# A change to a kernel

A Trainium2 kernel in raw Bass. Each change is traced through the code before it is run; then its result is given, and at the end why.

## The inputs

From the reference program:

~~~python
D_MODEL = 1024
BATCH = 1
SEQ = 256
DEPTH = 2
CHUNK = 64
Q_BLOCK = 128
NORM_EPS = 1e-6
RWKV_HEADS = 8
RWKV_HEAD_DIM = 64
RWKV_WIDTH = RWKV_HEADS * RWKV_HEAD_DIM
DECAY_LORA = 64
ICLR_LORA = 64
GATE_LORA = 128
DECAY_SCALE = math.exp(-0.5)
LNX_EPS = 64e-5
MLA_HEADS = 8
Q_LORA = 384
KV_LORA = 256
QK_NOPE = 64
QK_ROPE = 32
V_HEAD = 64
ROPE_THETA = 10000.0
D_FF = 2816
N_EXPERTS = 8
TOP_K = 2
D_FF_EXPERT = 3584
N_DENSE = (DEPTH + 1) // 2
N_MOE = DEPTH // 2
SHIFT_SIZES = (RWKV_WIDTH, RWKV_WIDTH, RWKV_WIDTH, DECAY_LORA, ICLR_LORA, GATE_LORA)
REST_SIZES = (Q_LORA, KV_LORA, QK_ROPE, D_MODEL, D_MODEL)
SHIFT_WIDTH = sum(SHIFT_SIZES)
IN_WIDTH = SHIFT_WIDTH + sum(REST_SIZES)
HEAD_DIM = 64
A_HEADS = 8
IDX_HEADS = 4
IDX_DIM = 64
TOPK_MAX = 256
B_HEADS = 4
B_VDIM = 2 * HEAD_DIM
D_A = A_HEADS * HEAD_DIM
D_B = B_HEADS * B_VDIM
FFN_HIDDEN = -(-8 * D_MODEL // (3 * 256)) * 256
EPS = 1e-6
DENSE_Q_BLOCK = 128
SPARSE_Q_BLOCK = 32
POS_OFFSET_MAX = 4096
def setup_inputs(seed=0):
    out = dict(first_inputs(seed))
    for name, value in second_inputs(seed + 1).items():
        if name != "x":
            out[name + "_2"] = value
    return out
def setup_inputs(seed=0):
    import zlib
    import numpy as np
    out = dict(_drawn_inputs(seed))
    spreads = {}
    factors = {'a0': 3.275,
     'k_k': 4.222,
     'lnx_g': 3.534,
     'lnx_b': 4.752,
     'q_norm': 7.506,
     'kv_norm': 3.501,
     'router_b': 3.096,
     'a_q_norm_2': 8.0,
     'a_k_norm_2': 8.0,
     'idx_k_norm_2': 3.684,
     'b_q_norm_2': 4.416,
     'b_k_norm_2': 4.991,
     'b_subln_2': 3.488}
    for name, (base, spread) in spreads.items():
        noise = np.random.default_rng([zlib.crc32(name.encode()), seed]).standard_normal(out[name].shape)
        drawn = base * np.exp(spread * noise) if base else spread * noise
        out[name] = __import__('jax').numpy.asarray(drawn.astype(out[name].dtype))
    for name, factor in factors.items():
        out[name] = (out[name] * factor).astype(out[name].dtype)
    return out
~~~

## The kernel

This version passes the check below. Parts that the changes do not touch are left out, as marked.

~~~python
import math
from contextlib import ExitStack
import numpy as np
import concourse.bass as bass
import concourse.mybir as mybir
F32 = mybir.dt.float32
I32 = mybir.dt.int32
ALU = mybir.AluOpType
ACT = mybir.ActivationFunctionType
AX = mybir.AxisListType
P = 128
T = 256
# ... lines 13 to 23 left out
SHIFT_W = SHIFT_M * P
FF = 2816
FF_E = 3584
EXPERTS = 8
FW = 256
SLOTS = 6
NB = 4
MLA_SCALE = 96 ** -0.5
HEAD_SCALE = 64 ** -0.5
K_SEL = 64
NEG = -1.0e30
GONE = -3.0e38
HELD = [4, 3, 2, 2, 1, 1, 1, 1]
NJ = 6
STRIP = 32
NS = NJ * P // STRIP
SPARE, PAIR = 6, 7
STATIC = [(r, m) for r, n in enumerate(HELD) for m in range(n)]
STRIPS = [(None, j) if c == 0 else STATIC[3 * j + c - 1] if 3 * j + c - 1 < len(STATIC) else
          ((None, PAIR), (None, PAIR), (None, SPARE))[3 * j + c - 1 - len(STATIC)]
          for j in range(NJ) for c in range(4)]
COPIED = [s for s, (r, q) in enumerate(STRIPS) if r is None and q >= SPARE]
SLOTS_E = NS * STRIP
NSTAT, NDYN = len(STATIC), NS - len(STATIC)
LATE = NS * STRIP - 3 * STRIP
FE = 512
CHUNKS_E = FF_E // FE
WIDE = 5
WAYS = 512
PHASES = [("g", 0), ("u", 0)] + [(kind, i - (kind == "d")) for i in range(1, CHUNKS_E) for kind in "gdu"] + \
    [("d", CHUNKS_E - 1)]
PIECES = [(kind, i, k) for kind, i in PHASES for k in range(KD)]
UNSEL = 1024.0
TWO_PI = 2 * math.pi
TWO_PI_HI = 6.28125
ROUND = 1.5 * 2 ** 23
# ... lines 60 to 66 stand in the diff
    _at += _w
NCONST = _at
NEAR = CONST["blk"][0]
MOD_NOW = 8
MODS_AT = [3, 2, 3, 2, 2, 3, 2, 3, 2, 2, 0]
V1 = {}
_at = 0
for _n, _w in [("ada_b0", 24), ("ada_b1", 24), ("norm_mix", 8), ("norm_ffn", 8), ("tshift_mu", 14), ("w0", 4),
               ("a0", 4), ("k_k", 4), ("k_a", 4), ("r_k", 4), ("lnx_g", 4), ("lnx_b", 4), ("q_norm", 3),
               ("kv_norm", 2), ("c", 8), ("norm_final", 8)]:
    V1[_n] = _at
    _at += _w
V2 = {}
_at = 0
for _n, _w in [("attn_norm", 8), ("ffn_norm", 8), ("gate_bias", 16), ("a_q_norm", 1), ("a_k_norm", 1),
               ("idx_k_norm", 1), ("b_q_norm", 1), ("b_k_norm", 1), ("b_subln", 1), ("diff_lambda", 4)]:
    V2[_n] = _at
    _at += _w
V2_ROWS = _at
B1_PIECES = [(256 * i, 256, [(0, P, 2 * i), (P, P, 2 * i + 1)]) for i in (6, 2, 3, 0, 1, 4, 5)]
B1_REST = [(1792, 256, [(0, P, 14), (P, P, 15)]), (2048, 256, [(0, P, 16), (P, P, 17)]),
           (2304, 160, [(0, P, 18), (64, 96, 19)])] + \
    [(2464 + 256 * i, 256, [(0, P, 20 + 2 * i), (P, P, 21 + 2 * i)]) for i in range(8)]
FILL_OPS, FILL_HALF, FILL_LEVEL = "RR", ("RMM", "RRMM"), ("MMR", "MMR", "MMR", "MMR", "MM")
FILL_CHUNK, FILL_END = ("R", "RM", "RM"), "RMM"
FILL_ALL = FILL_OPS + "".join(FILL_HALF) + "".join(FILL_LEVEL) + 4 * "".join(FILL_CHUNK) + FILL_END
YA_AT = [[m] for m in range(8)]
GATES_AT = {"B": [[0, 1], [2, 3], [4], [5, 6], [7]], "A": [[8], [9], [10], [11], [12], [13], [14], [15], []]}
B2_PIECES = [(1536, 256, 8), (1792, 68, "idx")] + [(1860 + 256 * i, 256, 11 + 2 * i) for i in range(4)] + \
    [(256 * i, 256, 2 * i) for i in range(4)] + [(at, 256, "nat") for at in (1024, 1280, 2884, 3140)] + \
    [(3396 + 256 * i, 256, "gate") for i in range(8)]
QK_TILES = 19
HN_GROUPS = [(8, 3), (11, 4), (15, 4), (0, 4), (4, 4)]
N_VEC_FIRST, N_VEC = 16, 62
LAM_INIT = [0.8 - 0.6 * math.exp(-0.3 * l) for l in range(2)]
def constants():
    k = np.zeros((P, NCONST), np.float32)
    def put(name, a, rows=slice(0, P)):
        at, w = CONST[name]
        k[rows, at:at + w] = a
    i, j = np.arange(P)[:, None], np.arange(P)[None, :]
    put("ident", i == j)
    put("blk", i // 64 == j // 64)
    ci, cj = i % 64, np.arange(64)[None, :]
    put("eye", ci == cj)
    put("strict", ci < cj)
    put("incl", ci <= cj)
# ... lines 114 to 125 stand in the diff
        r96[64 + n, 80 + n] = 1
    put("rot96", r96)
    q = np.concatenate([i + 0 * j, i + P + 0 * j, i + P + 0 * j], 1)
    kk = np.concatenate([j + 0 * i, j + 0 * i, j + P + 0 * i], 1)
    put("mla", np.where(kk // CHUNK <= q // CHUNK, 0, NEG))
    put("causal", np.where(kk <= q, 0, NEG))
    put("reset", (np.arange(T) % CHUNK != 0)[None, :])
    f = np.zeros((P, 2), np.float32)
# ... lines 134 to 140 stand in the diff
    put("tri", i < j)
    e8 = np.arange(EXPERTS)[None, :]
    put("index", e8 + 0 * i)
    put("again", (np.arange(TT * EXPERTS) % EXPERTS != 0)[None, :] + 0 * i)
    put("row", 1 + np.arange(STRIP)[None, :] + 0 * i)
    put("held", EXPERTS * STRIP * np.array(HELD)[None, :] + 0 * i)
    put("held_rows", STRIP * np.array(HELD)[None, :] + 0 * i)
    put("steps", EXPERTS * STRIP * e8 + 0 * i)
    put("nth_row", STRIP * e8 * (e8 <= SPARE) + 0 * i)
    put("strip_at", np.array([STRIP * m for _, m in STATIC], np.float32)[None, :] + 0 * i)
    return k
class Turns:
    def __init__(self, n):
        self.n, self.pos, self.done, self.per = n, 0, [0] * n, 0
    def next(self):
        b = self.pos % self.n
        self.pos += 1
        k = self.done[b]
        self.done[b] += 1
        return b, k, self.per
    def start(self, per):
        self.pos = -(-self.pos // self.n) * self.n
        self.before, self.per = list(self.done), per
    def end(self, trips):
        assert all(d - b == self.per for d, b in zip(self.done, self.before))
        self.per = 0
        self.done = [b + trips * (d - b) for b, d in zip(self.before, self.done)]
def build(nc, A, out):
    ctx = ExitStack()
    with ctx:
        def sb(name, shape, dt=F32):
            return ctx.enter_context(nc.sbuf_tensor(name, shape, dt))
        def sem(name):
            return ctx.enter_context(nc.semaphore(name))
        ring = sb("ring", [P, SLOTS, 2048])
        x = sb("x", [P, KD, T])
# ... lines 177 to 182 left out
        sh = sb("sh", [P, SHIFT_M, T])
        qa = sb("qa", [P, 6, T])
        sg = sb("sg", [P, 16, T])
        state = sb("state", [P, RJ, 64])
        xrhs = sb("xrhs", [P, 512])
        mod = sb("mod", [P, 24])
        mod_next = sb("mod_next", [P, 24])
        mod_last = sb("mod_last", [P, 24])
        gain = sb("gain", [P, 8])
        ncol = sb("ncol", [P, 12])
        cpad = sb("cpad", [P, KD + 1, 43])
        small = sb("small", [P, 128])
        pc = sb("pc", [P, RJ, NCH])
        iwt = sb("iwt", [P, TT, 4])
        up = sb("up", [P, 2, 512])
        rt = sb("rt", [P, KD * STRIP + 1])
        place_ids = sb("place_ids", [P, 2 * EXPERTS], I32)
        bank = [ctx.enter_context(nc.psum_tensor(f"bank{i}", [P, 512], F32)) for i in range(NB)]
        accum = ctx.enter_context(nc.psum_tensor("accum", [P, KD, T], F32))
        area = [b[:, :] for b in bank] + [accum[:, 2 * i:2 * i + 2, :].rearrange("p j t -> p (j t)") for i in range(4)]
        ring_loaded = [sem(f"ring_loaded{i}") for i in range(SLOTS)]
        ring_used = [sem(f"ring_used{i}") for i in range(SLOTS)]
        filled = [sem(f"filled{i}") for i in range(NB + 4)]
        drained = [sem(f"drained{i}") for i in range(NB + 4)]
        dve_step, act_step = sem("dve_step"), sem("act_step")
        silu_ready = sem("silu_ready")
        acc_full = sem("acc_full")
        angles = sem("angles")
        selected, ids_ready, grouped, weighted = sem("selected"), sem("ids_ready"), sem("grouped"), sem("weighted")
        strips_known = sem("strips_known")
        wide_loaded = [sem(f"wide_loaded{i}") for i in range(WIDE)]
        wide_used = [sem(f"wide_used{i}") for i in range(WIDE)]
        copied = sem("copied")
        consts_in = sem("consts_in")
        cum_ready = sem("cum_ready")
# ... lines 218 to 223 stand in the diff
        level_ready = sem("level_ready")
        logits_ready = sem("logits_ready")
        merged = sem("merged")
        mod_loaded, mod_used = [sem(f"mod_loaded{i}") for i in range(3)], [sem(f"mod_used{i}") for i in range(3)]
        mod_full, mod_summed, mod_copied = sem("mod_full"), sem("mod_summed"), sem("mod_copied")
        c_in, ident_in, cpad_zeroed = sem("c_in"), sem("ident_in"), sem("cpad_zeroed")
        out_stored = sem("out_stored")
        pos_in = sem("pos_in")
        powers_ready = sem("powers_ready")
        probs = sem("probs")
        qnormed = sem("qnormed")
        scaled_h = sem("scaled_h")
        rooted = sem("rooted")
        inverted = sem("inverted")
        roped = sem("roped")
        index_roped = sem("index_roped")
        router_exp = sem("router_exp")
        router_in, router_zeroed = sem("router_in"), sem("router_zeroed")
        rwkv_ops = sem("rwkv_ops")
        scores_max = sem("scores_max")
        shifted = sem("shifted")
        sig_g = sem("sig_g")
        silu_c = sem("silu_c")
        sines = sem("sines")
        gates_open = sem("gates_open")
        squared = sem("squared")
        x_squared, squares_added = sem("x_squared"), sem("squares_added")
        state_ready = sem("state_ready")
        tanh_w = sem("tanh_w")
        up_in = sem("up_in")
        vectors_in, vectors_first = sem("vectors_in"), sem("vectors_first")
        vectors_zeroed = sem("vectors_zeroed")
        x_in = sem("x_in")
        x_ready = sem("x_ready")
        yg_ready = sem("yg_ready")
        ysub = sem("ysub")
        sent, heard, used_banks = {}, {}, {}
        def one(name):
            sent[name] = sent.get(name, 0) + 1
            return 1
# ... lines 264 to 267 left out
            def next_of(name, per=1):
                k = heard[who, name] = heard.get((who, name), 0) + per
                return k
            def read_out(key):
                b, k, per = used_banks[key]
                return drained[b], count(k + 1, per)
            def full(key):
                b, k, per = used_banks[key]
                return filled[b], count(k + 1, per)
# ... lines 277 to 280 left out
        def psum_of(key):
            return area[used_banks[key][0]]
        def reader_of(key):
            return drained[used_banks[key][0]]
# ... lines 285 to 291 left out
        def c(name, lo=0, hi=None):
            a, w = CONST[name]
            return con[:, a + lo:a + (w if hi is None else hi)]
# ... lines 295 to 299 left out
        zeros = cpad[:, 0, 0:1].to_broadcast([P, P])
# ... lines 301 to 372 left out
        qk, qkr = tiles(0, 20), tiles(5, 20)
        avn, bvn = (slot4(i).rearrange("p (a n) -> p a n", a=TT) for i in (10, 11))
        sq2, rs2, rtmp = sh[:, 0:4, :], sh[:, 4:8, :], sh[:, 8:12, :]
# ... lines 376 to 386 left out
        upto, before, base, nth_at, nth_rank = (words(8) for _ in range(5))
# ... lines 388 to 400 left out
        def attention_plan(tag):
            if tag[0] == "mla":
                return sm1, pb1, pT1, oT1, c("mla"), MLA_SCALE, 8, 1
            if tag[0] == "A":
                return sm2, pb2, pT2, oA2, selm, HEAD_SCALE, 8, 1
            return sm2, pb2, pT2, oB2, c("causal"), HEAD_SCALE, 4, 2
        block = ctx.enter_context(nc.Block())
        @block.tensor
        def _(pe):
# ... lines 410 to 424 left out
            def take_beside(key, among=range(4)):
# ... lines 426 to 433 left out
            def take_upper(key):
                return take_beside(key, range(2, 4))
# ... lines 436 to 455 left out
            def sumsq(tag, groups, src=sq, take=take):
                pe.wait_ge(squared, next_of("squared"))
                for g, js in enumerate(groups):
                    t, f = take(tag + (g,))
                    contract(t[:, 0:T], len(js), lambda k: ones[:, :], lambda k: src[:, js[k], :]).then_inc(f, 1)
            def sums(tag, mat, n, src, take=take):
                for g in range(0, n, 2):
                    w = min(2, n - g)
                    t, f = take(tag + (g // 2,))
                    mm(t[:, 0:w * T], mat, src[:, g:g + w, :], last=True).then_inc(f, 1)
# ... lines 466 to 481 left out
            def attention(tag, q_of, k_of, v_of, rows, take_scores, beside=None, first=None):
# ... lines 483 to 489 left out
                def scores_ahead(hd):
                    if tag[0] == "B":
                        scores([2 * hd, 2 * hd + 1])
                    elif tag[0] == "mla":
# ... lines 494 to 531 left out
            def zeroed_columns(key, take=take):
                t, f = take(key)
                mm(t[:, 0:TT], zeros, con[:, 0:TT], True, False, skip=True)
# ... lines 535 to 599 left out
            def project(tag, kt, src, pair=None, parts=None):
                def part(at, k):
# ... lines 602 to 605 left out
                for q in range(D // n):
                    s, w = piece(kt)
                    for m in range(n // P):
                        at = q * (n // P) + m
                        t, f = take(tag + (at,))
                        contract(t[:, 0:T], kt, lambda k: w(k, m * P, m * P + P), lambda k: part(at, k)).then_inc(f, 1)
# ... lines 612 to 668 left out
            def ffn(key, rows, pair):
                n, mods = FF // FW, key == ("ffn", 0)
                for i in range(n):
# ... lines 672 to 676 left out
                    for b in range(0 if i else 4):
                        mm(accum[:, 2 * b:2 * b + 2, :].rearrange("p m t -> p (m t)"), zeros, con[:, 0:512],
# ... lines 679 to 702 left out
            def experts(norm):
# ... lines 704 to 752 left out
                for n, (kind, i, k) in enumerate(PIECES):
# ... lines 754 to 831 left out
            for l in range(2):
# ... lines 833 to 864 left out
                for _, n, ms in B1_PIECES:
                    s, w = piece(8, n)
                    for lo, M, at in ms:
# ... lines 868 to 883 left out
                        elif i == 8:
# ... lines 885 to 887 left out
                            sums(("kk", l), blk, 4, sqk)
# ... lines 889 to 896 left out
                def token_products(a, name, lt, rt_):
                    ts = [take((name, l, a, par)) for par in range(2)]
                    for j in range(RJ):
                        for par, (t, f) in enumerate(ts):
# ... lines 901 to 922 left out
                sums(("bonus", l), blk, 4, bon)
# ... lines 924 to 955 left out
                for ch in range(NCH):
# ... lines 957 to 960 left out
                    for name in ("X", "Y"):
                        ts = [take((name, l, ch, par)) for par in range(2)]
                        for j in range(RJ):
                            for par, (t, f) in enumerate(ts):
# ... lines 965 to 1008 left out
                def turned_query(hd):
                    pe.wait_ge(*read_out(("q", l, hd)))
                    t, f = take(("qrot", l, hd))
                    mm(t[0:96, 0:T], c("rot96")[0:96, :], qraw[0:96, hd, :], last=True).then_inc(f, 1)
                pe.wait_ge(qnormed, next_of("qnormed"))
                t, f = take(("krot", l))
                mm(t[0:96, 0:T], c("rot96")[0:96, :], qa[0:96, 5, :], last=True).then_inc(f, 1)
# ... lines 1016 to 1020 left out
                sums(("ymean", l), blk, 4, yT, take_upper)
                s, w = piece(3, 384)
                for hd in range(4, 8):
                    head_query(hd, w)
                    if hd == 6:
                        pe.wait_ge(squared, next_of("squared"))
                        sums(("yvar", l), blk, 4, ysq, take_upper)
# ... lines 1028 to 1049 left out
                        pe.wait_ge(*read_out(("vn_", l, 1)))
                    return mvn[:, kt, hd * 64:hd * 64 + 64]
                def latent_values():
                    for a in range(TT):
                        t, f = take(("vn_", l, a))
                        contract(t[:, 0:512], 2, lambda k: qa[:, 3 + k, a * P:(a + 1) * P],
                                 lambda k: w(k, 0, 1024).rearrange("p (g e) -> p g e", e=P)[:, :, 64:128]).then_inc(f, 1)
                    release.append(s)
                pe.wait_ge(roped, next_of("roped"))
                pe.wait_ge(*read_out(("kn_", l, 0)))
                def roped_query(u, a):
                    if u == 2 and a == 0:
                        pe.wait_ge(*read_out(("kn_", l, 3)))
                    if u == 4 and a == 0:
                        pe.wait_ge(roped, next_of("roped"))
                    return qrot[0:96, u, a * P:(a + 1) * P]
                attention(("mla", l), roped_query,
                          lambda u, n: krot[0:96, u, 0:n],
                          latent_value,
                          lambda hd: slice(64 * (hd % 2), 64 * (hd % 2) + 64), take_upper, out_tiles, latent_values)
                pe.wait_ge(*read_out(("mla", l, "o", 7)))
                project(("yb", l), 4, oT1)
                project(("wo", l), 8, mrg1, norm_sums(("n2", l), take_upper, True), merged)
                if l == 0:
                    ffn(("ffn", 0), ("n2", 0, "rows"), norm_sums(("n1", 1)))
                else:
                    pe.wait_ge(router_in, next_of("router_in", 32))
                    t, f = take(("logit_parts",))
                    for k in range(KD):
                        r = slice(STRIP * (k % 4), STRIP * (k % 4 + 1))
                        ins = mm(t[r, 0:T], rt[:, k * STRIP:(k + 1) * STRIP], normed_h(k), k < 4, k >= 4, last=True, skip=True)
                    ins.then_inc(f, 1)
                    experts(two_norm_sums())
                pe.wait_ge(x_ready, next_of("x_ready", 4))
            for l in range(2):
                def head_sums(i):
# ... lines 1086 to 1095 stand in the diff
                        t, f = take_beside(("idx", l, hd))
                        r = slice(64 * (hd % 2), 64 * (hd % 2) + 64)
                        mm(t[:, 0:P], qkr[r, 8 + hd // 2, 0:P], qkr[r, 10, 0:P], last=True)
                        mm(t[:, P:3 * P], qkr[r, 8 + hd // 2, P:T], qkr[r, 10, 0:T], last=True).then_inc(f, 1)
# ... lines 1100 to 1125 stand in the diff
                        if m % 2 == 0:
                            held[:] = piece(8, 256)
                        s, w = held
                        t, f = take(("gt", l, m))
                        lo = m % 2 * P
                        contract(t[:, 0:T], KD, lambda k: w(k, lo, lo + P), lambda k: h[:, k, :]).then_inc(f, 1)
                        if m % 2:
                            release.append(s)
                def beside_b(hd):
                    gate_tiles("B", hd)
                def beside_a(hd):
                    gate_tiles("A", hd)
                    if hd == 0:
                        pe.wait_ge(squared, next_of("squared"))
                        sums(("yb2", l), ones[:, :], 4, sq2, take_beside)
                for _, n, kind in B2_PIECES:
                    if kind == "gate":
                        break
                    s, w = piece(8, n)
                    if kind == "nat":
                        for a in range(TT):
                            t, f = take(("nat", l, nat, a))
                            contract(t[:, 0:n], KD, lambda k: h[:, k, a * P:(a + 1) * P],
                                     lambda k: w(k, 0, n)).then_inc(f, 1)
                            if a:
                                release.append(s)
                            between(u)
                            u += 1
                        nat += 1
                    elif kind == "idx":
                        t, f = take(("tr", l, 10))
                        for k in range(KD):
                            for half in range(2):
                                ins = mm(t[64 * half:64 * half + 64, 0:T], w(k, 0, 64), h[:, k, :], k == 0, k == KD - 1,
                                         last=k == KD - 1, skip=True)
                        ins.then_inc(f, 1)
# ... lines 1162 to 1183 left out
                attention(("B", l),
                          lambda u, a: qkr[side(u), 11 + u // 2, a * P:(a + 1) * P],
                          lambda u, n: qkr[side(u), 15 + u // 2, 0:n],
                          lambda hd, kt: bvn[:, kt, hd * P:hd * P + P], lambda hd: slice(0, P), take_beside, beside_b)
                attention(("A", l),
                          lambda u, a: qkr[side(u), u // 2, a * P:(a + 1) * P],
                          lambda u, n: qkr[side(u), 4 + u // 2, 0:n],
                          lambda hd, kt: avn[:, kt, hd * 64:hd * 64 + 64], side, take_beside, beside_a)
# ... lines 1192 to 1195 left out
                project(("wo2", l), 8, mrg2, norm_sums(("m2", l), take_beside, True), merged)
# ... lines 1197 to 1207 left out
        def _(act):
# ... lines 1209 to 1330 left out
            for b, name in enumerate(("positions", "positions_2")):
# ... lines 1332 to 1337 left out
            for l in range(2):
# ... lines 1339 to 1381 left out
                for i, m in enumerate([at for _, _, ms in B1_PIECES for _, _, at in ms]):
# ... lines 1383 to 1477 left out
                attention(("mla", l), latent_values)
# ... lines 1479 to 1504 left out
                    for k in range(KD):
                        t = psum_of(("dynamic", k))
                        act.wait_ge(*full(("dynamic", k)))
                        fn(first_slots(hgT[:, k, :]), t[:, 0:NJ * STRIP].rearrange("p (j i) -> p j i", i=STRIP), ACT.Copy)
                        fn(hgT[:, k, LATE:], t[:, NJ * STRIP:NDYN * STRIP], ACT.Copy).then_inc(reader_of(("dynamic", k)), 1)
                    act.wait_ge(weighted, next_of("weighted"))
                    for kind, i in PHASES:
                        if kind == "g":
                            for j in range(NJ if i else 0):
                                act.wait_ge(*full(("eht", i - 1, j)))
                                fn(hidT(j, 0, FE), psum_of(("eht", i - 1, j)), ACT.Copy).then_inc(reader_of(("eht", i - 1, j)), 1)
                            for j in range(NJ):
                                act.wait_ge(*full(("eg", i, j)))
                                fn(hid_e[:, j, :], psum_of(("eg", i, j)), ACT.Silu).then_inc(reader_of(("eg", i, j)), 1)
                            if not i:
                                for q in range(3):
                                    act.wait_ge(*full(("picks", q)))
                                    fn(pick_out[:, 2 * q:2 * q + 2, :], psum_of(("picks", q)).rearrange("p (j t) -> p j t", t=T),
                                       ACT.Copy).then_inc(reader_of(("picks", q)), 1)
                    for j in range(NJ):
                        act.wait_ge(*full(("eht", CHUNKS_E - 1, j)))
                        fn(hidT(j, 0, FE), psum_of(("eht", CHUNKS_E - 1, j)), ACT.Copy).then_inc(reader_of(("eht", CHUNKS_E - 1, j)), 1)
                if l == 0:
                    x_squares()
            table_of_roots()
            for p in range(4):
                act.wait_ge(x_ready, next_of("x_ready"))
                square_pair(p)
                fn(sqg[:, 2 * p:2 * p + 2, :], xg[:, 2 * p:2 * p + 2, :], ACT.Square).then_inc(x_squared, one("x_squared"))
            column_roots(("m1", 0, 0), 0, 2)
            column_roots(("nf", 0), 4)
            for l in range(2):
                if l:
                    column_roots(("m1", l, 0), 0)
                def head_squares(i):
                    g, n = HN_GROUPS[i]
                    fn(sq2[:, 0:n, :], qk[:, g:g + n, :], ACT.Square).then_inc(squared, one("squared"))
                def head_roots(i):
                    g, n = HN_GROUPS[i]
                    root_by_log([(("hn", l, g, j), min(2, n - 2 * j)) for j in range((n + 1) // 2)], rs2, 64, 0)
                def between(u):
                    if u == 2:
                        act.wait_ge(*read_out(("tr", l, 10)))
                        head_squares(0)
                    elif u == 5:
                        head_roots(0)
                    elif u == 8:
                        act.wait_ge(*read_out(("tr", l, 14)))
                        head_squares(1)
                    elif u == 9:
                        head_roots(1)
                    elif u == 10:
                        for hd in range(4):
                            act.wait_ge(*full(("idx", l, hd)))
                            nc.scalar.activation(rl[:, hd, :], psum_of(("idx", l, hd))[:, 0:384], ACT.Relu, scale=HEAD_SCALE
                                                 ).then_inc(reader_of(("idx", l, hd)), 1)
                    elif u == 12:
                        act.wait_ge(*read_out(("tr", l, 18)))
                        head_squares(2)
                    elif u == 13:
                        head_roots(2)
                    elif u == 16:
                        act.wait_ge(*read_out(("tr", l, 3)))
                        head_squares(3)
                    elif u == 18:
                        head_roots(3)
                    elif u == 20:
                        act.wait_ge(*read_out(("tr", l, 7)))
                        head_squares(4)
                    elif u == 22:
                        head_roots(4)
                def gate_copies(tag, hd):
                    for m in GATES_AT[tag][hd + 1]:
                        act.wait_ge(*full(("gt", l, m)))
                        fn(sg[:, m, :], psum_of(("gt", l, m))[:, 0:T], ACT.Identity, bias=col2(l, "gate_bias", m)
                           ).then_inc(reader_of(("gt", l, m)), 1)
                def beside_b(hd):
                    if hd != 1:
                        gate_copies("B", hd - 2 if hd else -1)
                def beside_a(hd):
                    if hd != 1:
                        gate_copies("A", hd - 2 if hd else -1)
                    if hd == 3:
                        root_by_log([(("yb2", l, 0), 2), (("yb2", l, 1), 2)], rs2, P, 0)
                    elif hd == 9:
                        for m in range(12, 16):
                            act.wait_ge(*read_out(("gt", l, m)))
                        for q in (2, 3, 0, 1):
                            fn(sg[:, 4 * q:4 * q + 4, :], sg[:, 4 * q:4 * q + 4, :], ACT.Sigmoid
                               ).then_inc(gates_open, one("gates_open"))
                nat, u = 0, 0
                for _, n, kind in B2_PIECES:
# ... lines 1597 to 1606 left out
                    elif kind == "idx":
                        act.wait_ge(*full(("tr", l, 10)))
                        nc.scalar.activation(qk[:, 10, :], psum_of(("tr", l, 10))[:, 0:T], ACT.Copy
# ... lines 1610 to 1618 left out
                    else:
                        for m in range(2):
                            act.wait_ge(*full(("tr", l, kind + m)))
                            nc.scalar.activation(qk[:, kind + m, :], psum_of(("tr", l, kind + m))[:, 0:T], ACT.Copy
# ... lines 1623 to 1649 left out
        def _(dve):
# ... lines 1651 to 1653 left out
            def tt(o, a, b, op):
                return V.tensor_tensor(o, a, b, op)
# ... lines 1656 to 1766 left out
            def pick(s, m, k, gt_, eq_, cum_, st):
# ... lines 1768 to 1776 left out
                V.tensor_tensor_scan(cum_, c("reset")[:, 1:2].to_broadcast([P, n]), eq_, 0.0, MUL, ADD).then_inc(dve_step, 1)
# ... lines 1778 to 1784 left out
            def part_of_mod(n):
                b = n % 3
                dve.wait_ge(mod_loaded[b], (n // 3 + 1) * 16)
                for k in range(KD):
                    w, by, to = mod_in[b][:, k * T:(k + 1) * T], cpad[:, k, 11:12], mod_part[:, n, :]
                    ins = stt(to, w, by, to, MUL, ADD) if k else ts(to, w, by)
# ... lines 1791 to 1794 left out
            def folded_sums():
                dve.wait_ge(*full(("mod_columns",)))
                t = psum_of(("mod_columns",))
                for w, dst in enumerate((mod_next, mod_last)):
# ... lines 1799 to 1836 left out
            def to_static(dst, src):
                at = 0
                for r, n in enumerate(HELD):
# ... lines 1840 to 1855 left out
            def route():
# ... lines 1857 to 1885 left out
                step(V.tensor_tensor_scan(upto, c("reset")[:, 1:2].to_broadcast([P, EXPERTS]), need, 0.0, MUL, ADD))
# ... lines 1887 to 1932 left out
            def rotary_angles():
# ... lines 1934 to 1937 left out
                for b in range(2):
                    for k, (add_turn, add_angle) in enumerate(((0.25, math.pi / 2), (0.0, 0.0))):
# ... lines 1940 to 1966 left out
            for l in range(2):
# ... lines 1968 to 2005 left out
                for j in range(RJ):
                    ins = V.tensor_tensor_scan(cum[:, j, :], c("reset"), dec[:, j, :], 0.0, MUL, ADD)
# ... lines 2008 to 2165 left out
                attention(("mla", l), None, beside_head)
# ... lines 2167 to 2237 left out
            for l in range(2):
# ... lines 2239 to 2260 left out
                def selection_scores(lo, hi, a):
# ... lines 2262 to 2267 left out
                    tt(s, s, c("causal", lo, hi), ADD).then_inc(dve_step, 1)
# ... lines 2269 to 2271 left out
                m8 = small[:, 48:56]
                def selection_rounds(lo, hi, first, last):
                    for r in range(first, last):
                        V.max(m8, wk[:, lo:hi]).then_inc(dve_step, 1)
                        dve.wait_ge(dve_step, stepped())
                        if r < K_SEL // 8 - 1:
                            V.match_replace(wk[:, lo:hi], m8, wk[:, lo:hi], GONE).then_inc(dve_step, 1)
                            dve.wait_ge(dve_step, stepped())
                def selection_pick(lo, hi):
                    pick(sc[:, lo:hi], m8[:, 7:8], K_SEL, gt[:, lo:hi], eq[:, lo:hi], cs_[:, lo:hi], 28)
                def selection(part):
                    if part == 1:
                        dve.wait_ge(*read_out(("idx", l, 3)))
                        selection_scores(0, P, 0)
                        selection_rounds(0, P, 0, 8)
                        selection_pick(0, P)
                    elif part == 2:
                        selection_scores(P, 3 * P, 1)
                        selection_rounds(P, 3 * P, 0, 2)
                    elif part == 3:
                        selection_rounds(P, 3 * P, 2, 6)
                    elif part == 4:
                        selection_rounds(P, 3 * P, 6, 8)
                        selection_pick(P, 3 * P)
                        ts(selm, gt, -1.0, -NEG, ADD, MUL).then_inc(dve_step, 1)
                        dve.wait_ge(dve_step, stepped())
                        tt(selm, selm, c("causal"), ADD).then_inc(dve_step, 1)
                        dve.wait_ge(dve_step, stepped())
                for part, (g, n) in enumerate(HN_GROUPS):
                    dve.wait_ge(rooted, next_of("rooted"))
                    for i in range(g, g + n):
                        name = ("a_q_norm" if i < 4 else "a_k_norm" if i < 8 else None if i < 10 else "idx_k_norm"
                                if i == 10 else "b_q_norm" if i < 15 else "b_k_norm")
                        if name:
                            ins = stt(qk[:, i, :], qk[:, i, :], col2(l, name), rs2[:, i - g, :], MUL, MUL)
                    ins.then_inc(headscaled, one("headscaled"))
# ... lines 2308 to 2322 stand in the diff
                            dve.wait_ge(dve_step, stepped())
                    if g == 8:
                        ins.then_inc(index_roped, one("index_roped"))
                    elif g == 4:
                        ins.then_inc(roped, one("roped"))
                    selection(part)
                def beside_a(hd):
                    if hd == 4:
                        dve.wait_ge(rooted, next_of("rooted"))
                        ts(small[:, 10:11], col2(l, "b_subln"), 1.0 - LAM_INIT[l]).then_inc(dve_step, 1)
                        dve.wait_ge(dve_step, stepped())
                        for j in range(4):
                            ins = stt(oB2[:, j, :], oB2[:, j, :], small[:, 10:11], rs2[:, j, :], MUL, MUL)
                        ins.then_inc(ysub, one("ysub"))
                attention(("B", l), small[:, 8 + l:9 + l])
                attention(("A", l), None, beside_a)
                for m in range(KD):
                    if m % 4 == 0:
                        dve.wait_ge(gates_open, next_of("gates_open"))
                    dve.wait_ge(*full(("ub", l, m)))
                    t = psum_of(("ub", l, m))
                    tt(mrg2[:, m, :], t[:, 0:T], sg[:, 8 + m, :], MUL).then_inc(reader_of(("ub", l, m)), 1)
                for m in range(KD):
                    if m % 4 == 0:
                        dve.wait_ge(gates_open, next_of("gates_open"))
                    dve.wait_ge(*full(("ua", l, m)))
                    t = psum_of(("ua", l, m))
                    tt(tmp2[:, m % 4, :], t[:, 0:T], sg[:, m, :], MUL).then_inc(reader_of(("ua", l, m)), 1)
                    dve.wait_ge(*read_out(("ua", l, m)))
                    tt(mrg2[:, m, :], mrg2[:, m, :], tmp2[:, m % 4, :], ADD).then_inc(merged, one("merged"))
                for m in range(KD):
                    dve.wait_ge(*full(("wo2", l, m)))
                    t = psum_of(("wo2", l, m))
                    tt(x[:, m, :], t[:, 0:T], x[:, m, :], ADD).then_inc(reader_of(("wo2", l, m)), 1)
                    if m in (4, 6):
                        add_squares(m // 2 - 1, more=2)
# ... lines 2359 to 2369 left out
        def _(sp_):
# ... lines 2371 to 2399 left out
            for l in range(2):
                if l == 0:
                    modulation(0, 0, 0, MOD_NOW)
                for i, (at, n, _) in enumerate(B1_PIECES):
# ... lines 2404 to 2424 left out
                else:
                    sp_.wait_ge(ids_ready, next_of("ids_ready"))
                    for n, (kind, i, k) in enumerate(PIECES):
# ... lines 2428 to 2430 left out
                        to = wide[n % WIDE]
# ... lines 2432 to 2436 left out
                        for r in range(EXPERTS):
# ... lines 2438 to 2442 left out
                            sp_.dma_start(to[:, r * WAYS:(r + 1) * WAYS], src.rearrange("o p n -> p (o n)")
# ... lines 2444 to 2455 left out
        def _(pool):
# ... lines 2457 to 2464 left out
                vector_in(l, V1["ada_b0"], tiled(A["ada_b"][l, 0]))
                vector_in(l, V1["ada_b1"], tiled(A["ada_b"][l, 1]))
                for name in ("norm_mix", "norm_ffn", "tshift_mu", "w0", "a0", "k_k", "k_a", "lnx_g", "lnx_b", "q_norm",
                             "kv_norm"):
                    vector_in(l, V1[name], tiled(A[name][l]))
                vector_in(l, V1["r_k"], A["r_k"][l].rearrange("(c q) n -> c (q n)", q=2))
                vector_in(l, V1["c"], tiled(A["c"][0]))
                vector_in(l, V1["norm_final"], tiled(A["norm_final"]))
            for l in range(2):
                for name in ("attn_norm", "ffn_norm", "gate_bias", "b_subln"):
                    vector_in(2, l * V2_ROWS + V2[name], tiled(A[name + "_2"][l]))
                for name in ("a_q_norm", "a_k_norm", "idx_k_norm", "b_q_norm", "b_k_norm"):
                    for col in (0, 64):
                        vector_in(2, l * V2_ROWS + V2[name], A[name + "_2"][l], 64, col)
                vector_in(2, l * V2_ROWS + V2["diff_lambda"], A["diff_lambda_2"][l], 64)
            for l in range(2):
                if l:
                    b, k, _ = used_banks["g", 0, 3]
                    pool.wait_ge(filled[b], k + 1)
                pool.dma_start(up[0:64, 0, :], A["w_up"][l]).then_inc(up_in, 16)
                pool.dma_start(up[64:128, 0, :], A["a_up"][l]).then_inc(up_in, 16)
                pool.dma_start(up[:, 1, :], A["g_up"][l]).then_inc(up_in, 16)
                if not l:
                    pool.wait_ge(router_zeroed, 1)
                    pool.dma_start(rt[:, 0:KD * STRIP].rearrange("p (c n) -> p c n", c=KD)[:, :, 0:EXPERTS],
                                   A["router_w"][0].rearrange("(c p) n -> p c n", p=P)).then_inc(router_in, 16)
                    pool.dma_start(rt[0:EXPERTS, KD * STRIP:KD * STRIP + 1], A["router_b"].rearrange("o n -> n o")
                                   ).then_inc(router_in, 16)
            pool.wait_ge(strips_known, 1)
            way = [pool.value_load(place_ids[0:1, EXPERTS + q:EXPERTS + q + 1], min_val=0, max_val=EXPERTS - 1)
                   for q in (SPARE, PAIR)]
            for n in range(len(PIECES)):
                pool.wait_ge(wide_loaded[n % WIDE], (n // WIDE + 1) * 16 * EXPERTS)
                if n > 1:
                    pool.wait_ge(wide_used[(n - 2) % WIDE], (n - 2) // WIDE + 1)
# ... lines 2500 to 2505 stand in the diff
        'w_up', 'a0', 'a_up', 'g_up', 'k_k', 'k_a', 'r_k', 'lnx_g', 'lnx_b', 'rwkv_out', 'q_norm', 'w_qb', 'kv_norm',
        'w_kvb', 'mla_out', 'w_o', 'ffn_w1', 'ffn_w3', 'ffn_w2', 'router_w', 'router_b', 'moe_w1', 'moe_w3', 'moe_w2',
        'positions_2', 'attn_norm_2', 'w_in_2', 'gate_bias_2', 'a_q_norm_2', 'a_k_norm_2', 'idx_k_norm_2',
        'b_q_norm_2', 'b_k_norm_2', 'diff_lambda_2', 'b_subln_2', 'w_up_a_2', 'w_up_b_2', 'w_out_2', 'ffn_norm_2',
        'w_ffn_in_2', 'w_ffn_out_2']
def kernel(**inputs):
    import numpy as _np
    import concourse.bacc as _bacc
    from concourse import mybir as _mybir
    from concourse.bass_utils import run_bass_kernel_spmd as _run
    nc = _bacc.Bacc("TRN2", target_bir_lowering=False, num_devices=1)
    arrays, A = {}, {}
    for name in _INS + ["consts"]:
        a = constants() if name == "consts" else _np.ascontiguousarray(inputs[name])
        arrays[f"in_{name}_dram"] = a
        A[name] = nc.dram_tensor(f"in_{name}_dram", a.shape, _mybir.dt.from_np(a.dtype), kind="ExternalInput").ap()
    out = nc.dram_tensor("out_0_dram", (1, T, D), F32, kind="ExternalOutput").ap()
    build(nc, A, out)
    r = _run(nc, [arrays], core_ids=[0])
    return r.results[0]["out_0_dram"]
~~~

## The check

Each version is built for the chip and then run in the instruction-level simulator with its race detector on. The run must end, and the outputs must be finite and agree with the reference within bounds. A version can fail by a data race, a semaphore race, a deadlock, NaN or inf, wrong values, a read of memory that it has not written, or a refusal by the build. The simulator fills memory that was never written with NaN and refuses most reads of bytes that still belong to an earlier tile.

## Change 1, to the kernel above

~~~diff
--- before.py
+++ after.py
@@ -60,7 +60,7 @@
 CONST = {}
 _at = 0
 for _n, _w in [("ident", P), ("freq", 2), ("eps", 3), ("pick_q", 12), ("blk", P), ("eye", 64), ("strict", 64), ("incl", 64), ("lvl0t", 64), ("lvl", 6 * 64),
-               ("rot64", P), ("rot96", 96), ("mla", 384), ("causal", 384), ("reset", T),
+               ("rot96", 96), ("mla", 384), ("causal", 384), ("reset", T),
                ("tri", P), ("index", EXPERTS), ("row", STRIP), ("held", EXPERTS), ("held_rows", EXPERTS), ("steps", EXPERTS),
                ("nth_row", EXPERTS), ("strip_at", NSTAT), ("again", TT * EXPERTS)]:
     CONST[_n] = (_at, _w)
@@ -114,12 +114,6 @@
     lv = [(ci // (2 << n) == cj // (2 << n)) & (ci % (2 << n) >= 1 << n) & (cj % (2 << n) < 1 << n) for n in range(6)]
     put("lvl", np.concatenate(lv, 1))
     put("lvl0t", (ci // 2 == cj // 2) & (cj % 2 >= 1) & (ci % 2 < 1))
-    r64 = np.zeros((P, P), np.float32)
-    for b in (0, 64):
-        for n in range(32):
-            r64[b + 32 + n, b + n] = -1
-            r64[b + n, b + 32 + n] = 1
-    put("rot64", r64)
     r96 = np.zeros((P, 96), np.float32)
     for n in range(16):
         r96[80 + n, 64 + n] = -1
@@ -134,7 +128,7 @@
     f32, f64 = np.float32(10000) ** (-np.arange(0, 32, 2, dtype=np.float32) / np.float32(32)), \
         np.float32(1) / np.float32(10000) ** (np.arange(0, 64, 2, dtype=np.float32) / np.float32(64))
     f[64:96, 0] = np.tile(f32, 2)
-    f[:, 1] = np.tile(f64, 4)
+    f[:, 1] = np.concatenate([-f64, f64, -f64, f64])
     put("freq", f)
     put("eps", np.array([EPS, LNX_EPS, 1e-12], np.float32)[None, :])
     put("pick_q", i % 32 == np.arange(12)[None, :])
@@ -218,6 +212,7 @@
         exps = sem("exps")
         h_ready = sem("h_ready")
         headscaled = sem("headscaled")
+        halves_swapped = sem("halves_swapped")
         kk_ready = sem("kk_ready")
         values_ready = sem("values_ready")
         lam_prod = sem("lam_prod")
@@ -1086,10 +1081,6 @@
                     g, n = HN_GROUPS[i]
                     pe.wait_ge(squared, next_of("squared"))
                     sums(("hn", l, g), blk, n, sq2, take_beside)
-                def head_turns(i):
-                    g, n = HN_GROUPS[i]
-                    pe.wait_ge(headscaled, next_of("headscaled"))
-                    sums(("rot", l, g), c("rot64"), n, qk[:, g:g + n, :], take_beside)
                 def index_scores():
                     pe.wait_ge(index_roped, next_of("index_roped"))
                     for hd in range(4):
@@ -1100,26 +1091,16 @@
                 def between(u):
                     if u == 5:
                         head_sums(0)
-                    elif u == 7:
-                        head_turns(0)
                     elif u == 9:
                         head_sums(1)
                     elif u == 10:
                         index_scores()
-                    elif u == 12:
-                        head_turns(1)
                     elif u == 13:
                         head_sums(2)
-                    elif u == 17:
-                        head_turns(2)
                     elif u == 18:
                         head_sums(3)
-                    elif u == 21:
-                        head_turns(3)
                     elif u == 22:
                         head_sums(4)
-                    elif u == 25:
-                        head_turns(4)
                 nat, u, held = 0, 0, []
                 def gate_tiles(tag, hd):
                     for m in GATES_AT[tag][hd + 1]:
@@ -2308,15 +2289,12 @@
                     dve.wait_ge(headscaled, sent["headscaled"])
                     for i in range(0, n, 2):
                         w = min(2, n - i)
-                        key = ("rot", l, g, i // 2)
                         cos = rope[:, 2:3, :].to_broadcast([P, w, T])
                         sin = rope[:, 3:4, :].to_broadcast([P, w, T])
-                        dve.wait_ge(*full(key))
-                        t = psum_of(key)
-                        tt(rtmp[:, i:i + w, :], t[:, 0:w * T].rearrange("p (j t) -> p j t", t=T), sin, MUL).then_inc(reader_of(key), 1)
-                        tt(qkr[:, g + i:g + i + w, :], qk[:, g + i:g + i + w, :], cos, MUL).then_inc(dve_step, 1)
+                        tt(qkr[:, g + i:g + i + w, :], qk[:, g + i:g + i + w, :], cos, MUL)
+                        dve.wait_ge(halves_swapped, next_of("halves_swapped"))
+                        tt(rtmp[:, i:i + w, :], rtmp[:, i:i + w, :], sin, MUL).then_inc(dve_step, 1)
                         dve.wait_ge(dve_step, stepped())
-                        dve.wait_ge(*read_out(key))
                         ins = tt(qkr[:, g + i:g + i + w, :], qkr[:, g + i:g + i + w, :], rtmp[:, i:i + w, :], ADD)
                         if i + w < n or g not in (8, 4):
                             ins.then_inc(dve_step, 1)
@@ -2500,6 +2478,14 @@
                 for b in (1, 0):
                     ins = pool.tensor_copy(copies[n % 2][:, b, :], wide[n % WIDE][:, bass.ds(way[b] * WAYS, WAYS)])
                 ins.then_inc(copied, 1)
+            for l in range(2):
+                for part, (g, n) in enumerate(HN_GROUPS):
+                    pool.wait_ge(headscaled, len(HN_GROUPS) * l + part + 1)
+                    for i in range(0, n, 2):
+                        w = min(2, n - i)
+                        for to, at in ((0, 32), (32, 0), (64, 96), (96, 64)):
+                            ins = pool.tensor_copy(rtmp[to:to + 32, i:i + w, :], qk[at:at + 32, g + i:g + i + w, :])
+                        ins.then_inc(halves_swapped, one("halves_swapped"))
         for (who, name), k in heard.items():
             assert k == sent.get(name, k), (who, name, k, sent.get(name))
 _INS = ['x', 'c', 'positions', 'ada_w', 'ada_b', 'norm_mix', 'norm_ffn', 'norm_final', 'w_in', 'tshift_mu', 'w0',
~~~

### Trace

1. The diff in order.
 - CONST drops "rot64" (128 columns), and its `put` goes.
 - `freq` column 1 becomes `[-f64, f64, -f64, f64]`.
 - A semaphore `halves_swapped` is added.
 - On PE, `head_turns`, with its `pe.wait_ge(headscaled, ...)` and its banks `("rot", l, g, ...)`, goes from u = 7, 12, 17, 21, 25.
 - On DVE, the rotary loop no longer reads PSUM. It multiplies `rtmp` in place after a wait on `halves_swapped`.
 - On Pool, after the expert copies, four `tensor_copy` per pair of tiles go from `qk` to `rtmp`, with one increment.

2. Constants. Removing 128 columns shifts the later ones, and `c(name)` follows CONST. `blk` precedes the removed entry, so `NEAR` does not move. The other rotation printed, `c("rot96")`, stays. Each `f64` has 32 entries, so the concatenation has 128, the height of `f[:, 1]`.

3. Are the signs right? The old matrix had -1 at `[b+32+n, b+n]` and 1 at `[b+n, b+32+n]`. So out[b+n] = -in[b+32+n] and out[b+32+n] = in[b+n]. Now the swap is plain and the angle in rows 0 to 31 and 64 to 95 is negated. Sine changes sign there; cosine, taken as the sine of angle plus pi/2, does not. The products equal the old ones. The body of `rotary_angles` is mostly left out; the printed `ROUND = 1.5 * 2 ** 23` is the constant that rounds either sign to nearest, so negative angles raise no printed objection.

4. Pool operands. The copies are SBUF to SBUF, 32 partitions by w by 256, with starts 0, 32, 64 and 96. No PSUM is touched. Input and output start in different quadrants; the Trainium skill does not say that a one-input Pool copy may not do so. For the group of 3, i = 0 gives w = 2 and i = 2 gives w = 1, within the four tiles of `rtmp`.

5. Does the increment on the fourth copy cover the first three? The skill's GPSIMD page has each instruction complete only when all eight cores are done, and the TensorE page calls each Q7 strict FIFO. Core 0 must finish copy 1 before it can answer for copy 4. No Pool instruction here reads what another Pool copy wrote. The increment covers all four.

6. Semaphore counts. Groups of 3, 4, 4, 4, 4 give two increments each, 10 per layer and 20 in all; DVE calls `next_of("halves_swapped")` equally often. Pool waits for `headscaled` 1 to 5 in layer 0 and 6 to 10 in layer 1; DVE raises it once a group. DVE's wait for `sent["headscaled"]` precedes the loop, so Pool is not starved. Pool's expert loop finishes with the first model and needs nothing from the second. No cycle appears.

7. `rtmp` reuse. In group 1, Pool overwrites `rtmp` after `headscaled` 2, whose increment rides on a DVE `stt` issued after group 0's ADDs. ScalarE and VectorE queues are strict FIFO by the PSUM page, so group 0's reads precede it. Within a group, i = 0 and i = 2 use separate tiles. The cosine product has lost its own increment, but the sine product after it has one, and DVE waits for that before the ADD. This closes.

8. What went with `head_turns`? Its wait on `headscaled` made PE wait until DVE had scaled group i, which is the read of `rs2`:
 `stt(qk[:, i, :], qk[:, i, :], col2(l, name), rs2[:, i - g, :], MUL, MUL)`.
 The old placing was turns(0) at u = 7 before sums(1) at 9; turns(1) at 12 before sums(2) at 13; turns(2) at 17 before sums(3) at 18; turns(3) at 21 before sums(4) at 22. So each bank filled by `head_sums(i + 1)` carried the fact that group i's `rs2` had been read.

9. Who writes `rs2`? ACT does, in `head_roots(i)`: `root_by_log([(("hn", l, g, j), ...)], rs2, 64, 0)`. `rs2` is `sh[:, 4:8, :]`, one copy for all groups, indexed from tile 0 each time. Its input is the bank `("hn", l, g, j)`, hence its chain back to PE.

10. Is another edge left from DVE's `rs2` read to ACT's next write? Group 0 to group 1: ACT at u = 8 waits for `read_out(("tr", l, 14))`, and the printed `tr` copies are ACT's own. It then writes squares, and PE at u = 9 waits for `squared` only and fills `hn` for group 11. ACT's `head_roots(1)` waits for that bank. `index_scores`, which waits for DVE's `index_roped`, comes at u = 10, after `head_sums(1)`. The bank reuse in `take_beside` waits on readers, and the printed readers of `tr`, `hn` and `idx` are on ACT. No DVE event stands in that chain.

11. A middle trip, group 2 to group 3. DVE after group 1 runs `selection(1)`: eight rounds of `V.max` with `match_replace`, each with a wait, then `selection_pick`. Only then does it take `rooted` for group 2 and read `rs2`. PE and ACT have `index_roped` (group 0) as the last DVE event; at u = 16 ACT squares group 3, at u = 18 PE sums it and ACT writes `rs2`. Group 2's values can be replaced before DVE reads them. Before the change, turns(2) at u = 17 held PE until the read.

12. Could an unseen line close this? The body of `root_by_log` and the `nat` branch on ACT are left out. `root_by_log` also serves `yb2`, and its printed arguments carry no headscaled count; the diff adds no wait on ACT. In the last case, group 4 to `yb2`, ordering remains: PE's attention needs the roped tiles first.

13. Removed banks. Fewer `take_beside` calls shift the rotation, and `used_banks` follows by key. Nothing reads `("rot", ...)` any more.

14. Weighing. The arithmetic, counts and Pool copies hold. The removed PE wait was the printed path from DVE's `rs2` reads to ACT's next `rs2` write, and no printed line replaces it. The access is unordered at every group boundary, so a race detector should report it ahead of any wrong value. The forecast is a data race on `rs2`; the remaining doubt lies in the unprinted ACT lines.

Verdict before the run: it fails with a data race (chance of passing: 14 in 100).

### Result

The version failed with a data race.

~~~text
RaceCondition: Single-core race (core 0)
WRITE(sh) without proper synchronization with prior op READ(sh) which is DVE instruction #1087, but this WRITE is only synchronized with DVE instructions through #1082.
Prior Instruction I-16763 : DVE TensorScalarPtr wait:S[rooted]>=5 out=[dt.float32@w4_set+2560:[[20480, 128], [1, 256]]] in=[dt.float32@w4_set+2560:[[20480, 128], [1, 256]], dt.float32@pv_set+290:[[384, 128], [1, 1]], dt.float32@sh_set+1536:[[3584, 128], [1, 256]]] op0=AluOpType.mult reverse0=False op1=AluOpType.mult reverse1=False apply_transpose=False is_tensor_scalar_addr=False is_scalar_tensor_tensor=True is_tensor_tensor_scan=False negate_second_output=False  update:S[headscaled]++1
Current Instruction I-13927 : ACT Activation wait:S[filled7]>=67 out=[dt.float32@sh_set+1536:[[3584, 128], [1, 512]]] in=[dt.float32@accum_set+1536:[[2048, 128], [1, 512]], dt.float32@con_set+130:[[2264, 128], [1, 1]], 0.015625, 0] func=ActivationFunctionType.Ln  update:S[drained7]++1
~~~

## Trying a fix

Step 10 found this: DVE #1087 is group 0's `stt` on tile 10, reading `rs2[:, 2, :]` (`sh_set+1536`); ACT's `Ln` from `filled7` is `head_roots(1)`, ordered only through #1082. ACT must wait for group i - 1's `headscaled` before each later `head_roots(i)`.

~~~diff
--- before.py
+++ after.py
@@ -1522,4 +1522,6 @@
                     fn(sq2[:, 0:n, :], qk[:, g:g + n, :], ACT.Square).then_inc(squared, one("squared"))
                 def head_roots(i):
+                    if i:
+                        act.wait_ge(headscaled, len(HN_GROUPS) * l + i)
                     g, n = HN_GROUPS[i]
                     root_by_log([(("hn", l, g, j), min(2, n - 2 * j)) for j in range((n + 1) // 2)], rs2, 64, 0)
~~~

The count 5l + i is reached once DVE has scaled group i - 1, so all four boundaries in both layers close. That scaling needs `rooted` of group i - 1 and earlier work only, so no cycle appears, and the explicit count leaves the `heard` assertion alone. The remaining risk is another edge once carried by `head_turns`, or a hidden conflict of Pool's writes to `rtmp`; both look less likely than a pass. Chance of passing: 83 in 100.

The patched version passed the check.

The run confirms that the added wait clears the reported race and that no other fault shows in the simulator; the patched version was not run on a chip. It cures the fault: the wait orders ACT's later writes of `rs2` after the scaling reads of the group before. It keeps the Pool swap, and gives up ACT's head start on `rs2`. The run does not test each of the four boundaries alone.

## Why change 1 failed

The rule, which the message applies, is that a write must be ordered after an earlier read of the same bytes. Before the change, `head_turns(0)` at u = 7 made PE wait for `headscaled` before `head_sums(1)` filled the bank that ACT waits on.

A chip could give wrong values: the Trainium skill's architecture page calls unsynced concurrent access a real hazard, and a late `stt` could read the next group's logarithms or roots (not run).

The trace in hindsight. Step 8 decided it by listing what went with `head_turns`; steps 9 and 10 followed `rs2` to the boundary that the message reports.

Step 11 has one wrong detail: "eight rounds of `V.max` with `match_replace`". `K_SEL // 8 - 1` is 7, so only seven rounds replace. The delay it describes still stands.

Step 12's "PE's attention needs the roped tiles first" rests on left-out PE lines, though the patched version adds no wait there and passes. Its doubt about left-out ACT lines, `root_by_log` among them, is settled by the result: no hidden wait covered this pair.

The patched version keeps the negated angles, the Pool copies and the `halves_swapped` counts, so the conclusions of steps 3 to 7 are borne out in the simulator.

To carry over. When a change removes a stage or a wait on any engine, list the waits that went with it and check whether one of them also ordered accesses to a buffer, here `rs2`, that the stage itself never touched. Where one did, some other ordering must remain or be added.
